# A change to a kernel

A Trainium2 kernel in Tile for eight cores. Each change is traced through the code before it is run; then its result is given, and at the end why.

## The inputs

From the reference program:

~~~python
D_MODEL = 2048
BATCH = 1
SEQ = 512
DEPTH = 1
CHUNK = 64
N_MIXERS = 2
EPS = 1e-6
SSM_EXPAND = 2
D_INNER = SSM_EXPAND * D_MODEL
SSM_HEADDIM = 64
SSM_HEADS = D_INNER // SSM_HEADDIM
SSM_GROUPS = 8
SSM_HEADS_PER_GROUP = SSM_HEADS // SSM_GROUPS
SSM_STATE = 128
SSM_CONV = 4
SSD_CHUNK = CHUNK
CONV_DIM = D_INNER + 2 * SSM_GROUPS * SSM_STATE
SSM_IN = D_INNER + CONV_DIM + SSM_HEADS
DT_MIN = 1e-3
DT_MAX = 1e-1
POOL_EXPAND = 2
D_POOL = POOL_EXPAND * D_MODEL
POOL_WINDOWS = (2, 4, 8, 16)
POOL_GROUPS = len(POOL_WINDOWS)
POOL_GROUP_DIM = D_POOL // POOL_GROUPS
kernel_name = "hybrid_ssd_multiscale_pool_trunk"
_drawn_inputs = setup_float32
def setup_float32(seed: int = 0) -> dict:
    key = jax.random.key(0)
    ks = jax.random.split(key, 20)
    n_a = (DEPTH + N_MIXERS - 1) // N_MIXERS
    n_b = DEPTH // N_MIXERS
    f32 = jnp.float32
    x = jax.random.normal(ks[0], (BATCH, SEQ, D_MODEL), f32)
    ln_g = 1.0 + 0.05 * jax.random.normal(ks[1], (DEPTH, D_MODEL), f32)
    final_g = 1.0 + 0.05 * jax.random.normal(ks[2], (D_MODEL,), f32)
    ssm_w_in = jax.random.normal(ks[3], (n_a, D_MODEL, SSM_IN), f32) * D_MODEL ** -0.5
    ssm_conv_w = jax.random.normal(ks[4], (n_a, SSM_CONV, CONV_DIM), f32) * SSM_CONV ** -0.5
    ssm_conv_b = 0.01 * jax.random.normal(ks[5], (n_a, CONV_DIM), f32)
    u_dt = jax.random.uniform(ks[6], (n_a, SSM_HEADS), f32)
    dt0 = jnp.exp(u_dt * (np.log(DT_MAX) - np.log(DT_MIN)) + np.log(DT_MIN))
    ssm_dt_bias = dt0 + jnp.log(-jnp.expm1(-dt0))
    ssm_a_log = jnp.log(jax.random.uniform(ks[7], (n_a, SSM_HEADS), f32, 1.0, 16.0))
    ssm_d = 1.0 + 0.1 * jax.random.normal(ks[8], (n_a, SSM_HEADS), f32)
    ssm_norm_g = 1.0 + 0.05 * jax.random.normal(ks[9], (n_a, D_INNER), f32)
    ssm_w_out = jax.random.normal(ks[10], (n_a, D_INNER, D_MODEL), f32) * D_INNER ** -0.5
    pool_w_in = jax.random.normal(ks[11], (n_b, D_MODEL, 2 * D_POOL), f32) * D_MODEL ** -0.5
    pool_w_group = jax.random.normal(ks[12], (n_b, POOL_GROUPS, POOL_GROUP_DIM, POOL_GROUP_DIM), f32) * POOL_GROUP_DIM ** -0.5
    pool_scale = 1.0 + 0.1 * jax.random.normal(ks[13], (n_b, D_POOL), f32)
    pool_w_out = jax.random.normal(ks[14], (n_b, D_POOL, D_MODEL), f32) * D_POOL ** -0.5
    return {"x": x, "ln_g": ln_g, "final_g": final_g,
            "ssm_w_in": ssm_w_in, "ssm_conv_w": ssm_conv_w, "ssm_conv_b": ssm_conv_b,
            "ssm_dt_bias": ssm_dt_bias, "ssm_a_log": ssm_a_log, "ssm_d": ssm_d,
            "ssm_norm_g": ssm_norm_g, "ssm_w_out": ssm_w_out,
            "pool_w_in": pool_w_in, "pool_w_group": pool_w_group,
            "pool_scale": pool_scale, "pool_w_out": pool_w_out}
def setup_float32(seed=0):
    import zlib
    import numpy as np
    out = dict(_drawn_inputs(seed))
    spreads = {}
    factors = {'ssm_conv_b': 5.767}
    for name, (base, spread) in spreads.items():
        noise = np.random.default_rng([zlib.crc32(name.encode()), seed]).standard_normal(out[name].shape)
        drawn = base * np.exp(spread * noise) if base else spread * noise
        out[name] = __import__('jax').numpy.asarray(drawn.astype(out[name].dtype))
    for name, factor in factors.items():
        out[name] = (out[name] * factor).astype(out[name].dtype)
    return out
def setup_inputs():
    return {k: jnp.asarray(v).astype(jnp.bfloat16) for k, v in setup_float32(0).items()}
~~~

## The kernel

This version passes the check below.

~~~python
from concourse import bass, mybir
BF = mybir.dt.bfloat16
F32 = mybir.dt.float32
ALU = mybir.AluOpType
ACTF = mybir.ActivationFunctionType
AX = mybir.AxisListType
EPS = 1e-6
D = 2048
T = 512
DI = 4096
KT = 16
W8 = ("core_a", "core_b", "hbm")
def input_shard_spec():
    return {
        "ssm_dt_bias": (None, W8),
        "ssm_a_log": (None, W8),
        "ssm_d": (None, W8),
        "ssm_norm_g": (None, W8),
        "ssm_w_out": (None, W8, None),
    }
def kernel(tc, ins, outs):
    nc = tc.nc
    out = outs[0]
    x = ins["x"]
    w_in = ins["ssm_w_in"]
    conv_w = ins["ssm_conv_w"]
    conv_b = ins["ssm_conv_b"]
    V, S, G, PE, SY = nc.vector, nc.scalar, nc.gpsimd, nc.tensor, nc.sync
    gpid = nc.gpsimd.partition_id()
    with tc.tile_pool(name="cst", bufs=1) as cst, \
         tc.tile_pool(name="wk", bufs=2) as wk, \
         tc.tile_pool(name="dram", bufs=1, space=bass.MemoryType.DRAM) as dram, \
         tc.tile_pool(name="ps", bufs=4, space=bass.MemoryType.PSUM) as ps:
        with tc.manual_schedule(engines={mybir.EngineType.PE, mybir.EngineType.Pool, mybir.EngineType.DVE, mybir.EngineType.Activation, mybir.EngineType.SP}):
            def sb(name, shape, dt=BF, tag=None):
                return cst.tile(shape, dt, name=name, tag=tag or name)
            def pA(name):
                return ps.tile([128, 512], F32, name=name, tag="A")
            def pB(name, shape=(128, 512), dt=F32):
                return ps.tile(list(shape), dt, name=name, tag="B")
            prow1 = sb("prow1", [16, 128])
            prow = sb("prow", [34, 128])
            hb = sb("hb", [128, 3, 8])
            xt = sb("xt", [128, 4, D], tag="t1")
            xv = x[0].rearrange("(a p) d -> p a d", p=128)
            wv = w_in[0].rearrange("(k p) n -> p k n", p=128)
            w_bc = sb("w_bc", [128, KT, 256])
            w_x = sb("w_x", [128, KT, 512], tag="t2")
            w_z = sb("w_z", [128, KT, 512])
            w_dt = sb("w_dt", [128, KT, 8])
            w_o = sb("w_o", [128, 4, D])
            S.dma_start(out=xt[:, :, 0:256], in_=xv[:, :, 0:256])
            SY.dma_start(out=prow1[:], in_=ins["ln_g"][0].rearrange("(k f) -> k f", f=128))
            pid = nc.sync.partition_id()
            def load_x(kg):
                SY.dma_start(out=xt[:, :, 512 * kg:512 * kg + 512], in_=xv[:, :, 512 * kg:512 * kg + 512])
            def load_wx(k0, k1):
                SY.dma_start(out=w_x[:, k0:k1, :], in_=wv[:, k0:k1, bass.ds(pid * 512 + 4096, 512)])
            load_wx(0, 2)
            SY.dma_start(out=xt[:, :, 256:512], in_=xv[:, :, 256:512])
            load_wx(2, 4)
            for kg in range(1, 4):
                load_x(kg)
                load_wx(4 * kg, 4 * kg + 4)
            for i, n in enumerate(("ssm_a_log", "ssm_dt_bias", "ssm_d")):
                SY.dma_start(out=hb[:, i, :], in_=ins[n][0:1, :].partition_broadcast(128))
            SY.dma_start(out=prow[30:34, :], in_=ins["ssm_norm_g"][0].rearrange("(k f) -> k f", f=128))
            SY.dma_start(out=w_dt[:], in_=wv[:, :, bass.ds(pid * 8 + 10240, 8)])
            for i in range(2):
                for kg in range(2):
                    ks = slice(8 * kg, 8 * kg + 8)
                    SY.dma_start(out=w_bc[:, ks, 128 * i:128 * i + 128],
                                 in_=wv[:, ks, bass.ds(pid * 128 + 8192 + 1024 * i, 128)])
            for kg in range(4):
                ks = slice(4 * kg, 4 * kg + 4)
                SY.dma_start(out=w_z[:, ks, :], in_=wv[:, ks, bass.ds(pid * 512, 512)])
            wov = ins["ssm_w_out"][0].rearrange("(k p) n -> p k n", p=128)
            for k in range(4):
                SY.dma_start(out=w_o[:, k, :], in_=wov[:, k, :])
            fg = sb("fg", [128, 256])
            xres = sb("xres", [128, 4, 256])
            for b in range(8):
                ps16, bs = slice(16 * b, 16 * b + 16), slice(256 * b, 256 * b + 256)
                SY.dma_start(out=fg[ps16, :], in_=ins["final_g"][bs].unsqueeze(0).partition_broadcast(16))
                SY.dma_start(out=xres[ps16, :, :],
                             in_=x[0].rearrange("(c q) d -> q c d", q=128)[bass.ds(pid * 16, 16), :, bs])
            ones = sb("ones", [128, 128])
            ident = sb("ident", [128, 128])
            U = sb("U", [128, 128])
            warm = sb("warm", [128, 512])
            V.memset(warm[:], 0.0)
            S.preload_act_table_set("natural_log_exp_and_others")
            G.memset(ones[:], 1.0)
            G.affine_select(out=ident[:], in_=ones[:], pattern=[[-1, 128]], compare_op=ALU.is_equal,
                            fill=0.0, base=0, channel_multiplier=1)
            for t in range(4):
                G.dma_start(out=prow[4 * t:4 * t + 4, :],
                            in_=conv_w[0, t, bass.ds(gpid * 512, 512)].rearrange("(k f) -> k f", f=128))
            G.dma_start(out=prow[16:20, :], in_=conv_w[0, :, bass.ds(gpid * 128 + 4096, 128)])
            G.dma_start(out=prow[20:24, :], in_=conv_w[0, :, bass.ds(gpid * 128 + 5120, 128)])
            G.dma_start(out=prow[24:28, :], in_=conv_b[0, bass.ds(gpid * 512, 512)].rearrange("(k f) -> k f", f=128))
            G.dma_start(out=prow[28:29, :], in_=conv_b[0:1, bass.ds(gpid * 128 + 4096, 128)])
            G.dma_start(out=prow[29:30, :], in_=conv_b[0:1, bass.ds(gpid * 128 + 5120, 128)])
            G.affine_select(out=U[:], in_=ones[:], pattern=[[1, 128]], compare_op=ALU.is_ge,
                            fill=0.0, base=0, channel_multiplier=-1)
            Ls = sb("Ls", [128, 128])
            G.affine_select(out=Ls[:], in_=ones[:], pattern=[[-1, 128]], compare_op=ALU.is_gt,
                            fill=0.0, base=0, channel_multiplier=1)
            epsc = sb("epsc", [128, 1], F32)
            G.memset(epsc[:], EPS)
            sel = sb("sel", [128, 2, 16])
            selz = sb("selz", [128, 3, 16])
            s16 = sb("s16", [128, 16], F32)
            comb = sb("comb", [128, 8, 16], F32)
            def consts():
                V.tensor_reduce(out=s16[:], in_=ident[:].rearrange("q (r p) -> q p r", p=16), axis=AX.X, op=ALU.add)
                V.memset(selz[:], 0.0)
                V.tensor_copy(sel[:, 0, :], s16[:])
                V.tensor_copy(sel[:, 1, :], s16[:])
                V.tensor_copy(selz[:, 1, :], s16[:])
                V.tensor_scalar(comb[:, 0, :], s16[:], 1.0 / D, None, ALU.mult)
                V.tensor_copy(comb[:, 1:8, :], comb[:, 0:1, :].to_broadcast([128, 7, 16]))
            wps = pB("wps")
            for _ in range(5):
                PE.matmul(wps[:], warm[:, 0:128], warm[:], start=True, stop=True)
            p1 = pB("p1", (128, 16), BF)
            PE.transpose(p1[:], prow1[:], ident[0:16, 0:16])
            lng = sb("lng", [128, 16], F32)
            V.tensor_copy(lng[:], p1[:])
            for _ in range(1):
                PE.matmul(wps[:], warm[:, 0:128], warm[:], start=True, stop=True)
            def taps(i):
                if i < 4:
                    return [cwh[:, 4 * t + i:4 * t + i + 1] for t in range(4)], cwh[:, 24 + i:25 + i]
                o = 16 + 4 * (i - 4)
                return [cwh[:, o + t:o + t + 1] for t in range(4)], cwh[:, 28 + i - 4:29 + i - 4]
            hT = sb("hT", [128, KT, T])
            accs = [pA("accx") for _ in range(4)]
            ssq = sb("ssq", [128, 4, 4], F32)
            xsq = sb("xsq", [128, 512], BF)
            xsq2 = sb("xsq2", [128, 512], BF)
            def stats(kg):
                for a in range(4):
                    xa = xt[:, a, 512 * kg:512 * kg + 512]
                    if a % 2 == 0:
                        S.activation(xsq[:], xa, ACTF.Square, accum_out=ssq[:, a, kg:kg + 1])
                    else:
                        V.scalar_tensor_tensor(xsq2[:], xa, 1.0, xa, ALU.mult, ALU.mult,
                                               accum_out=ssq[:, a, kg:kg + 1])
            pc = sb("pc", [128, 34], F32)
            cwh = sb("cwh", [128, 30], F32)
            rhl = sb("rhl", [128, 2, 4])
            rb_ps = pB("rb_ps")
            def rstd_bcast():
                for a in range(4):
                    for i in range(2):
                        PE.matmul(rb_ps[:, 128 * a:128 * a + 128], rhl[:, i, a:a + 1].to_broadcast([128, 128]), ident[:],
                                  start=(i == 0), stop=(i == 1))
            rstd = sb("rstd", [128, 4], F32)
            rstd_b = sb("rstd_b", [128, T], F32)
            rstd_h = sb("rstd_h", [128, T], F32)
            def xT(k):
                tp = pB("tp", (128, 512), BF)
                for a in range(4):
                    PE.transpose(tp[:, 128 * a:128 * a + 128], xt[:, a, 128 * k:128 * k + 128], ident[:])
                if k % 2 == 1:
                    S.activation(hT[:, k, :], tp[:], ACTF.Copy, scale=lng[:, k:k + 1])
                else:
                    V.tensor_scalar(hT[:, k, :], tp[:], lng[:, k:k + 1], None, ALU.mult)
            def xmm(k, i):
                PE.matmul(accs[i][:], w_x[:, k, 128 * i:128 * i + 128], hT[:, k, :], start=(k == 0), stop=(k == KT - 1))
            def token_rstd():
                V.tensor_reduce(out=rstd[:], in_=ssq[:], axis=AX.X, op=ALU.add)
                S.activation(rstd[:], rstd[:], ACTF.Ln, scale=1.0 / D, bias=epsc[:])
                S.activation(rstd[:], rstd[:], ACTF.Exp, scale=-0.5)
                V.tensor_copy(rhl[:, 0, :], rstd[:])
                V.tensor_tensor(rhl[:, 1, :], rstd[:], rhl[:, 0, :], ALU.subtract)
            hbf = sb("hbf", [128, 3, 8], F32)
            aneg = sb("aneg", [128, 8], F32)
            Dc = sb("Dc", [128, 4], F32)
            def params():
                pp = pB("pp", (128, 34), BF)
                PE.transpose(pp[:], prow[:], ident[0:34, 0:34])
                V.tensor_copy(pc[:], pp[:])
                V.tensor_scalar(cwh[:], pc[:, 0:30], 0.5, None, ALU.mult)
                V.tensor_copy(hbf[:], hb[:])
                S.activation(aneg[:], hbf[:, 0, :], ACTF.Exp)
                V.tensor_scalar(aneg[:], aneg[:], -1.0, None, ALU.mult)
                for h in range(2):
                    V.tensor_copy(Dc[64 * h:64 * h + 64, :], hbf[64 * h:64 * h + 64, 2, h::2])
            lead = {0: [0, 1], 1: [2, 3], 3: [4], 4: [5], 5: [6], 6: [7, 8], 7: [9], 8: [10, 11], 9: [12], 10: [13, 14], 11: [15]}
            for k in range(12):
                for t in lead.get(k, []):
                    xT(t)
                for i in range(4):
                    xmm(k, i)
                if k in (3, 5, 7, 9):
                    stats((k - 3) // 2)
                if k == 4:
                    consts()
                if k == 8:
                    params()
                if k == 10:
                    token_rstd()
            rstd_bcast()
            V.tensor_copy(rstd_b[:], rb_ps[:])
            for k in range(12, 16):
                xmm(k, 0)
            xs = [sb(f"xs{i}", [128, T]) for i in range(6)]
            xsD = sb("xsD", [128, 4, T])
            class Conv:
                def __init__(self, i):
                    self.i = i
                    self.w, self.b = taps(i)
                def xr(self, acc):
                    self.x = wk.tile([128, T + 4], BF, name="xr")
                    V.memset(self.x[:, 0:3], 0.0)
                    V.tensor_tensor(self.x[:, 3:3 + T], acc[:], rstd_b[:], ALU.mult)
                    self.t0 = wk.tile([128, T], F32, name="t0")
                    S.activation(self.t0[:], self.x[:, 0:T], ACTF.Identity, bias=self.b, scale=self.w[0])
                def s(self, t):
                    V.scalar_tensor_tensor(self.t0[:], self.x[:, t:t + T], self.w[t], self.t0[:], ALU.mult, ALU.add)
                def th(self):
                    self.h = wk.tile([128, T], F32, name="th")
                    S.activation(self.h[:], self.t0[:], ACTF.Tanh)
                def fin(self):
                    V.scalar_tensor_tensor(xs[self.i][:], self.h[:], 1.0, self.t0[:], ALU.add, ALU.mult)
                def skip(self):
                    S.activation(xsD[:, self.i, :], xs[self.i][:], ACTF.Copy, scale=Dc[:, self.i:self.i + 1])
            cx = [Conv(i) for i in range(4)]
            cB, cC = Conv(4), Conv(5)
            Bm, Cm = xs[4], xs[5]
            cx[0].xr(accs[0])
            dps = pB("dps", (128, 4, 8))
            for c in range(4):
                for k in range(KT):
                    PE.matmul(dps[:, c, :], hT[:, k, 128 * c:128 * c + 128], w_dt[:, k, :],
                              start=(k == 0), stop=(k == KT - 1))
            d1 = sb("d1", [128, 4, 8], F32)
            d2 = sb("d2", [128, 4, 8], F32)
            dtv = sb("dtv", [128, 4, 8], F32)
            abf = sb("abf", [128, 4, 8])
            cx[0].s(1)
            V.tensor_tensor(d1[:], dps[:], rstd[:].unsqueeze(2).to_broadcast([128, 4, 8]), ALU.mult)
            V.tensor_tensor(d1[:], d1[:], hbf[:, 1, :].unsqueeze(1).to_broadcast([128, 4, 8]), ALU.add)
            V.scalar_tensor_tensor(d2[:], d1[:], -1.0, d1[:], ALU.mult, ALU.min)
            S.activation(d2[:], d2[:], ACTF.Exp)
            S.activation(d2[:], d2[:], ACTF.Ln, bias=1.0)
            cx[0].s(2)
            V.scalar_tensor_tensor(dtv[:], d1[:], 0.0, d2[:], ALU.max, ALU.add)
            for k in range(12, 16):
                xmm(k, 1)
            cx[0].s(3)
            V.tensor_tensor(abf[:], dtv[:], aneg[:].unsqueeze(1).to_broadcast([128, 4, 8]), ALU.mult)
            cx[0].th()
            cx[1].xr(accs[1])
            for k in range(12, 16):
                xmm(k, 2)
            cx[2].xr(accs[2])
            cx[0].fin()
            for k in range(12, 16):
                xmm(k, 3)
            ewl = sb("ewl", [128, 2, 4, 8], F32)
            wts = sb("wts", [128, 6, 8], F32)
            cbm = sb("cbm", [128, 4, 128])
            Bt = sb("Bt", [128, 4, 128])
            Wl = [sb(f"Wl{c}", [128, 8, 128]) for c in range(3)]
            def decay_pre1():
                for c in range(3):
                    G.tensor_tensor(Wl[c][:], Ls[:].unsqueeze(1).to_broadcast([128, 8, 128]),
                                    abf[:, c, :].unsqueeze(2).to_broadcast([128, 8, 128]), ALU.mult)
            ecr = sb("ecr", [24, 128])
            ecd = dram.tile([24, 128], BF, name="ecd")
            ec = sb("ec", [128, 24 * 128])
            cst32 = sb("cst32", [24, 128], F32)
            cs3 = sb("cs3", [128, 8], F32)
            csd = dram.tile([8, 128], F32, name="csd")
            csb = sb("csb", [128, 8 * 128], F32)
            def decay_cs():
                cps = pB("cps", (128, 3, 32))
                ab32 = abf[:].rearrange("p c r -> p (c r)")
                PE.matmul(cps[:, 0, :], Ls[:], ab32, start=True, stop=True)
                PE.matmul(cps[:, 1, :], ones[:], ab32, start=True, stop=True)
                PE.matmul(cps[:, 2, :], U[:], ab32, start=True, stop=True)
                cst = pB("cst", (24, 128))
                PE.matmul(cst[:], abf[:, 1:4, :].rearrange("p c r -> p (c r)"), U[:], start=True, stop=True)
                S.activation(ewl[:].rearrange("p a c r -> p a (c r)"), cps[:, 0:2, :], ACTF.Exp)
                S.activation(ecr[:], cst[:], ACTF.Exp)
                S.copy(cst32[:], cst[:])
                S.copy(cs3[:], cps[:, 2, 24:32])
                SY.dma_start(out=ecd[:, :], in_=ecr[:])
                SY.dma_start(out=csd[:, :], in_=cst32[16:24, :])
                SY.dma_start(out=ec[:], in_=ecd[:, :].rearrange("r l -> (r l)").unsqueeze(0).partition_broadcast(128))
                SY.dma_start(out=csb[:], in_=csd[:, :].rearrange("r l -> (r l)").unsqueeze(0).partition_broadcast(128))
            def decay3():
                decs[3] = sb("dec3", [128, 8, 128])
                for r in range(8):
                    V.tensor_scalar(csb[:, 128 * r:128 * r + 128], csb[:, 128 * r:128 * r + 128], cs3[:, r:r + 1], 0.0,
                                    ALU.subtract, ALU.min)
                S.activation(decs[3][:].rearrange("p r l -> p (r l)"), csb[:], ACTF.Exp)
            def state_weights():
                V.tensor_copy(wts[:, 0, :], ewl[:, 0, 0, :])
                V.tensor_copy(wts[:, 2, :], ewl[:, 0, 1, :])
                V.tensor_copy(wts[:, 5, :], ewl[:, 0, 2, :])
                V.tensor_tensor(wts[:, 1, :], ewl[:, 0, 0, :], ewl[:, 1, 1, :], ALU.mult)
                V.tensor_tensor(wts[:, 3:5, :], wts[:, 1:3, :], ewl[:, 1, 2:3, :].to_broadcast([128, 2, 8]), ALU.mult)
            def decay_pre2():
                cbp = pB("cbp", (128, 4, 128))
                for c in range(4):
                    sl = slice(128 * c, 128 * c + 128)
                    PE.matmul(cbp[:, c, :], Bm[:, sl], Cm[:, sl], start=True, stop=True)
                btp = pB("btp", (128, 4, 128), BF)
                for c in range(4):
                    PE.transpose(btp[:, c, :], Bm[:, 128 * c:128 * c + 128], ident[:])
                S.copy(Bt[:], btp[:])
                V.tensor_tensor(cbm[:], cbp[:], U[:].unsqueeze(1).to_broadcast([128, 4, 128]), ALU.mult)
            M = [sb(f"M{c}", [128, 8, 128]) for c in range(4)]
            Ce = [None] + [sb(f"Ce{c}", [128, 8, 128]) for c in range(1, 4)]
            decs = {}
            def decayA(c, h):
                if h == 0:
                    decs[c] = sb(f"dec{c}", [128, 8, 128])
                hs = slice(4 * h, 4 * h + 4)
                sg = pB("sg", (128, 4, 128))
                for q in range(4):
                    PE.matmul(sg[:, q, :], Wl[c][:, 4 * h + q, :], U[:], start=True, stop=True)
                S.activation(decs[c][:, hs, :], sg[:], ACTF.Exp)
            def decayM(c, eng=G):
                eng.tensor_tensor(M[c][:], decs[c][:], cbm[:, c, :].unsqueeze(1).to_broadcast([128, 8, 128]), ALU.mult)
            def decayB(c, eng=V):
                eng.tensor_tensor(Ce[c][:], ec[:, 1024 * (c - 1):1024 * c].rearrange("p (r l) -> p r l", r=8),
                                Cm[:, 128 * c:128 * c + 128].unsqueeze(1).to_broadcast([128, 8, 128]), ALU.mult)
            xdt = sb("xdt", [128, 4, 4, 128])
            xdw = sb("xdw", [128, 6, 4, 128])
            def xpose(i):
                xp = pB("xp", (128, 4, 2, 64), BF)
                for c in range(4):
                    PE.transpose(xp[:, c].rearrange("p h d -> p (h d)"), xs[i][:, 128 * c:128 * c + 128], ident[:])
                V.tensor_tensor(xdt[:, :, i, :].rearrange("p c (h d) -> p c h d", h=2), xp[:],
                                dtv[:, :, 2 * i:2 * i + 2].unsqueeze(3).to_broadcast([128, 4, 2, 64]), ALU.mult)
                for v, n in ((0, 1), (1, 2), (3, 3)):
                    G.tensor_tensor(xdw[:, v:v + n, i, :].rearrange("p c (h d) -> p c h d", h=2),
                                    xdt[:, 0:n, i, :].rearrange("p c (h d) -> p c h d", h=2),
                                    wts[:, v:v + n, 2 * i:2 * i + 2].unsqueeze(3).to_broadcast([128, n, 2, 64]), ALU.mult)
            def proj(w, i, name, alloc, mid={}):
                acc = alloc(name)
                for k in range(KT):
                    if k in mid:
                        mid[k]()
                    PE.matmul(acc[:], w[:, k, 128 * i:128 * i + 128], hT[:, k, :], start=(k == 0), stop=(k == KT - 1))
                return acc
            def zproj(c, mid={}):
                acc = pA("accz")
                sl = slice(128 * c, 128 * c + 128)
                for i in range(4):
                    for k in range(KT):
                        if (i, k) in mid:
                            mid[i, k]()
                        PE.matmul(acc[:, 128 * i:128 * i + 128], w_z[:, k, 128 * i:128 * i + 128], hT[:, k, sl],
                                  start=(k == 0), stop=(k == KT - 1))
                return acc
            us = [sb(f"us{c}", [128, 4, 128]) for c in range(4)]
            sq = [sb(f"sq{c}", [128, 4, 128]) for c in range(4)]
            sz = sb("sz", [128, 4, 4, 128])
            zt = {}
            def gate_zA(c, acc):
                zr = wk.tile([128, 4, 128], BF, name="zr")
                V.tensor_tensor(zr[:], acc[:].rearrange("p (i l) -> p i l", i=4),
                                rstd_h[:, 128 * c:128 * c + 128].unsqueeze(1).to_broadcast([128, 4, 128]), ALU.mult)
                zt[c] = zr
                if c < 3:
                    gate_zT(c)
            def gate_zT(c):
                th = wk.tile([128, 4, 128], BF, name="zth")
                S.activation(th[:], zt[c][:], ACTF.Tanh)
                zt[c] = zt[c], th
            def gate_zB(c):
                zr, th = zt[c]
                V.scalar_tensor_tensor(sz[:, c], th[:], 1.0, zr[:], ALU.add, ALU.mult)
            Sb = [None] + [sb(f"Sb{c}", [128, 8, 64]) for c in range(1, 4)]
            def states():
                v = 0
                for c in range(1, 4):
                    up = pB("up")
                    for e in range(c):
                        PE.matmul(up[:], Bt[:, e, :], xdw[:, v].rearrange("p a b -> p (a b)"), start=(e == 0), stop=(e == c - 1))
                        v += 1
                    S.copy(Sb[c][:].rearrange("p r d -> p (r d)"), up[:])
            def ychunk(c):
                yp = pA("yp")
                for i in range(4):
                    for h in range(2):
                        r = 2 * i + h
                        o = yp[64 * h:64 * h + 64, 128 * i:128 * i + 128]
                        PE.matmul(o, xdt[:, c, i, 64 * h:64 * h + 64], M[c][:, r, :], start=True, stop=(c == 0))
                        if c > 0:
                            PE.matmul(o, Sb[c][:, r, :], Ce[c][:, r, :], start=False, stop=True)
                yD = wk.tile([128, 4, 128], BF, name="yD")
                sl = slice(128 * c, 128 * c + 128)
                V.tensor_tensor(yD[:], yp[:].rearrange("p (i l) -> p i l", i=4), xsD[:, :, sl], ALU.add)
                yDs[c] = yD
            yDs = {}
            def gate_y(c):
                V.tensor_tensor(us[c][:], yDs[c][:], sz[:, c], ALU.mult)
                S.activation(sq[c][:], us[c][:], ACTF.Square)
            def pair(a, b, t):
                a.s(t)
                b.s(t)
            wb = [w_bc[:, :, 128 * i:128 * i + 128] for i in range(2)]
            decay_pre1()
            G.tensor_scalar(w_o[:, 0, :], w_o[:, 0, :], pc[:, 30:31], None, ALU.mult)
            pair(cx[1], cx[2], 1)
            aB = proj(wb[0], 0, "accbc", pA, {8: decay_cs})
            cx[0].skip()
            cx[1].s(2)
            state_weights()
            cx[2].s(2)
            decayA(0, 0)
            cx[1].s(3)
            cx[1].th()
            cx[2].s(3)
            cx[2].th()
            cx[1].fin()
            cB.xr(aB)
            cx[2].fin()
            cx[3].xr(accs[3])
            def m1():
                decayA(0, 1)
            def m2():
                decayA(1, 0)
                cx[1].skip()
                pair(cB, cx[3], 1)
            aC = proj(wb[1], 0, "accbc", pA, {4: m1, 10: m2})
            xpose(0)
            pair(cB, cx[3], 2)
            def m3():
                decayA(1, 1)
                S.mul(rstd_h[:], rstd_b[:], 0.5)
            def m4():
                xpose(1)
                cB.s(3)
                cB.th()
                cx[3].s(3)
                cx[3].th()
                cC.xr(aC)
            def m5():
                decayA(2, 0)
                cB.fin()
                cx[3].fin()
                cx[2].skip()
                cC.s(1)
            z0 = zproj(0, {(0, 12): m3, (1, 12): m4, (3, 0): m5})
            xpose(2)
            cC.s(2)
            cC.s(3)
            cC.th()
            gate_zA(0, z0)
            cC.fin()
            def m6():
                decayA(2, 1)
                cx[3].skip()
            def m7():
                xpose(3)
                gate_zB(0)
            def m8():
                decay_pre2()
                decayM(0, V)
                decayM(1)
                decayB(2, G)
                decayM(2)
            z1 = zproj(1, {(1, 0): m6, (2, 4): m7})
            gate_zA(1, z1)
            def m9():
                V.tensor_scalar(w_o[:, 3, :], w_o[:, 3, :], pc[:, 33:34], None, ALU.mult)
            def m10():
                V.tensor_scalar(w_o[:, 2, :], w_o[:, 2, :], pc[:, 32:33], None, ALU.mult)
                for h in range(2):
                    hs = slice(1024 * h, 1024 * h + 1024)
                    S.activation(w_o[:, 1, hs], w_o[:, 1, hs], ACTF.Copy, scale=pc[:, 31:32])
            z2 = zproj(2, {(1, 0): m8, (1, 12): m9, (2, 12): m10})
            ychunk(0)
            gate_y(0)
            decayB(1)
            gate_zA(2, z2)
            gate_zB(1)
            states()
            gate_zB(2)
            decayB(3)
            S.preload_act_table_set("natural_log_exp_and_others")
            WD = D + 2
            recv = sb("recv", [128, 4, WD], tag="t2")
            every = sb("every", [128, 4, D], tag="t1")
            ssg = sb("ssg", [128, 4, 8], F32)
            fins = [sb(f"fin{c}", [128, 256]) for c in range(4)]
            with tc.collective(replica_groups=[list(range(8))],
                               shared_outs=[recv[:], every[:], ssg[:]], sems=16) as cc:
                selv = sel[:].rearrange("q a b -> q (a b)")
                selh = [selz[:, 1:3, :].rearrange("q a b -> q (a b)"), selz[:, 0:2, :].rearrange("q a b -> q (a b)")]
                pts = {}
                fs = {}
                incs = {}
                def send(c, lo, hi, last):
                    inc = cc.remote_dma_broadcast_einops(recv[:, c, lo:hi], pts[c][:, lo:hi], remote_sem=cc.sems[8 if c == 3 and last else c],
                                                         rearrange="R (S p) f -> S (R p) f")
                    if c == 3 and last:
                        cc.wait_inc(cc.sems[8], inc, acquire=[recv[:, c, lo:hi]])
                        return
                    incs[c] = incs.get(c, 0) + inc
                    if last:
                        cc.wait_inc(cc.sems[c], incs[c], acquire=[recv[:, c, 0:D] if c == 3 else recv[:, c, :]])
                def outproj(c, n, hook=None, hook2=None):
                    if n == 0:
                        pts[c] = wk.tile([128, WD], BF, name="pt")
                    pt = pts[c]
                    if n == (1 if c == 3 else 2):
                        sp = pB("sp", (128, 1))
                        for k in range(4):
                            PE.matmul(sp[:], sq[c][:, k, :], ones[:, 0:1], start=(k == 0), stop=(k == 3))
                        V.tensor_copy(pt[:, D:D + 1], sp[:])
                        V.tensor_tensor(pt[:, D + 1:D + 2], sp[:], pt[:, D:D + 1], ALU.subtract)
                    if c == 3 and n == 3:
                        for h in range(2):
                            op = pA("op")
                            cs_ = slice(1536 + 256 * h, 1792 + 256 * h)
                            for k in range(4):
                                PE.matmul(op[:, 0:256], us[c][:, k, :], w_o[:, k, cs_], start=(k == 0), stop=(k == 3))
                            if h == 0:
                                hook()
                            (S.copy if h == 0 else V.tensor_copy)(pt[:, cs_], op[:, 0:256])
                        hook2()
                    else:
                        op = pA("op")
                        for k in range(4):
                            PE.matmul(op[:], us[c][:, k, :], w_o[:, k, 512 * n:512 * n + 512], start=(k == 0), stop=(k == 3))
                            if k == 1 and hook:
                                hook()
                        (S.copy if n % 2 == 0 else V.tensor_copy)(pt[:, 512 * n:512 * n + 512], op[:])
                    if n == 1:
                        send(c, 0, 1024, False)
                        if c == 3:
                            inc = cc.remote_dma_broadcast_einops(recv[:, c, D:D + 2], pt[:, D:D + 2], remote_sem=cc.sems[4],
                                                                 rearrange="R (S p) f -> S (R p) f")
                            cc.wait_inc(cc.sems[4], inc, acquire=[recv[:, c, D:D + 2]])
                    if c == 3 and n == 2:
                        send(c, 1024, 1536, False)
                        cc.wait_inc(cc.sems[c], incs[c], acquire=[recv[:, c, 0:1536]])
                    if n == 3:
                        send(c, 1536 if c == 3 else 1024, D if c == 3 else WD, True)
                def row_scale(c):
                    s_ = pB("s_", (128, 4))
                    for j in range(4):
                        for i in range(2):
                            PE.matmul(s_[32 * j:32 * j + 32, 0:1], selv, recv[:, c, D + i:D + i + 1],
                                      start=(i == 0), stop=(i == 1))
                    sr = wk.tile([128, 1], F32, name="sr")
                    S.activation(sr[:], s_[:, 0:1], ACTF.Ln, scale=1.0 / DI, bias=epsc[:])
                    S.activation(sr[:], sr[:], ACTF.Exp, scale=-0.5)
                    return sr
                def gathered(c, ts, js=range(4)):
                    for t in ts:
                        for h in range(2):
                            for j in js:
                                lo = 512 * j + 256 * h
                                PE.matmul(t[32 * j:32 * j + 32, :], selh[h], recv[:, c, lo:lo + 256], start=(h == 0), stop=(h == 1))
                ob = sb("ob", [128, 2, D], tag="hT")
                late_t = {}
                def late(c, sr, f, ps=slice(0, 128)):
                    if c not in late_t:
                        late_t[c] = wk.tile([128, 1], F32, name="ssum"), wk.tile([128, 256], F32, name="rr")
                    ssum, rr = late_t[c]
                    def p0():
                        V.scalar_tensor_tensor(rr[ps, :], f[ps, :], sr[ps, :], xres[ps, c, :], ALU.mult, ALU.add)
                    def p1():
                        S.activation(xsq[ps, 0:256], rr[ps, :], ACTF.Square, accum_out=ssum[ps, :])
                        V.tensor_tensor(fins[c][ps, :], rr[ps, :], fg[ps, :], ALU.mult)
                    def rows(j0, j1, m):
                        ev = every[:, c, 512 * j0:512 * j1]
                        inc = cc.remote_dma_broadcast_einops(ev, fins[c][32 * j0:32 * j1, :], remote_sem=cc.sems[m],
                                                             repeat="R (b p) f -> S (R p) (b f)", sizes={"b": 2 * (j1 - j0)})
                        cc.wait_inc(cc.sems[m], inc, acquire=[ev])
                    def sums():
                        inc = cc.remote_dma_broadcast_einops(ssg[:, c, :], ssum[:], remote_sem=cc.sems[9 + c],
                                                             repeat="R (b p) f -> S (R p) (b f)", sizes={"b": 8})
                        cc.wait_inc(cc.sems[9 + c], inc, acquire=[ssg[:, c, :]])
                    return p0, p1, rows, sums
                def early(c, sr, f):
                    ssum = wk.tile([128, 1], F32, name="ssum")
                    rr = wk.tile([128, 256], F32, name="rr")
                    rg = wk.tile([128, 256], BF, name="rg")
                    V.scalar_tensor_tensor(rr[:], f[:], sr[:], xres[:, c, :], ALU.mult, ALU.add)
                    S.activation(xsq[:, 0:256], rr[:], ACTF.Square, accum_out=ssum[:])
                    V.tensor_tensor(rg[:], rr[:], fg[:], ALU.mult)
                    return ssum, rg
                def early_out(c, ssum, rg):
                    s2 = pB("s2", (128, 1))
                    PE.matmul(s2[:], comb[:].rearrange("q a b -> q (a b)"), ssum[:], start=True, stop=True)
                    rs = wk.tile([128, 1], F32, name="rs")
                    S.activation(rs[:], s2[:], ACTF.Ln, bias=epsc[:])
                    S.activation(rs[:], rs[:], ACTF.Exp, scale=-0.5)
                    V.tensor_scalar(fins[c][:], rg[:], rs[:], None, ALU.mult)
                    inc = cc.remote_dma_broadcast_einops(every[:, c, :], fins[c][:], remote_sem=cc.sems[5 + c],
                                                         repeat="R (b p) f -> S (R p) (b f)", sizes={"b": 8})
                    cc.wait_inc(cc.sems[5 + c], inc, acquire=[every[:, c, :]])
                    for j in range(4):
                        js = slice(512 * j, 512 * j + 512)
                        SY.dma_start(out=out[0, 128 * c:128 * c + 128, js], in_=every[:, c, js])
                def row_norm(c):
                    rs = wk.tile([128, 1], F32, name="rs")
                    V.tensor_reduce(out=rs[:], in_=ssg[:, c, :], axis=AX.X, op=ALU.add)
                    S.activation(rs[:], rs[:], ACTF.Ln, scale=1.0 / D, bias=epsc[:])
                    S.activation(rs[:], rs[:], ACTF.Exp, scale=-0.5)
                    return rs
                def scale_rows(c, rs, j):
                    js = slice(512 * j, 512 * j + 512)
                    V.tensor_scalar(ob[:, c % 2, js], every[:, c, js], rs[:], None, ALU.mult)
                def store(c, j0, j1):
                    js = slice(512 * j0, 512 * j1)
                    SY.dma_start(out=out[0, 128 * c:128 * c + 128, js], in_=ob[:, c % 2, js])
                def y(c):
                    ychunk(c)
                    gate_y(c)
                def comb_hook(c):
                    sr = row_scale(c)
                    f = pB("f", (128, 256))
                    gathered(c, (f,))
                    held = early(c, sr, f)
                    return lambda: early_out(c, *held)
                outproj(0, 0)
                outproj(0, 1, lambda: y(1))
                outproj(0, 2)
                outproj(0, 3)
                outproj(1, 0)
                decay3()
                outproj(1, 1, lambda: y(2))
                outproj(1, 2)
                outproj(1, 3)
                held = {}
                def first(c):
                    held[c] = comb_hook(c)
                z3 = zproj(3, {(0, 4): lambda: first(0), (1, 12): lambda: (held[0](), decayM(3, V)), (2, 6): lambda: first(1)})
                gate_zA(3, z3)
                outproj(2, 0, lambda: held[1]())
                gate_zT(3)
                S.preload_act_table_set("natural_log_exp_and_others")
                outproj(2, 1)
                ychunk(3)
                outproj(2, 2)
                gate_zB(3)
                gate_y(3)
                outproj(2, 3)
                outproj(3, 0)
                outproj(3, 1)
                outproj(3, 2)
                sr2 = row_scale(2)
                f2 = pB("f", (128, 256))
                gathered(2, (f2,))
                parts2 = late(2, sr2, f2)
                outproj(3, 3, lambda: parts2[0](), lambda: parts2[1]())
                parts2[3]()
                parts2[2](0, 2, 7)
                parts2[2](2, 4, 15)
                sr3 = row_scale(3)
                f3 = pB("f", (128, 256))
                gathered(3, (f3,), range(3))
                parts3 = late(3, sr3, f3, slice(0, 96))
                f4 = pB("f", (128, 256))
                gathered(3, (f4,), (3,))
                parts4 = late(3, sr3, f4, slice(96, 128))
                parts3[0]()
                parts3[1]()
                parts3[2](0, 2, 13)
                rs2 = row_norm(2)
                parts4[0]()
                scale_rows(2, rs2, 0)
                store(2, 0, 1)
                parts4[1]()
                parts4[3]()
                parts4[2](2, 4, 14)
                scale_rows(2, rs2, 1)
                store(2, 1, 2)
                scale_rows(2, rs2, 2)
                store(2, 2, 3)
                rs3 = row_norm(3)
                scale_rows(2, rs2, 3)
                store(2, 3, 4)
                for j in range(2):
                    scale_rows(3, rs3, j)
                    store(3, j, j + 1)
                scale_rows(3, rs3, 2)
                scale_rows(3, rs3, 3)
                store(3, 2, 4)
~~~

## The check

Each version is built for the chip and then run in the instruction-level simulator with its race detector on. The run must end, and the outputs must be finite and agree with the reference within bounds. A version can fail by a data race, a semaphore race, a deadlock, NaN or inf, wrong values, a read of memory that it has not written, or a refusal by the build. The simulator fills memory that was never written with NaN and refuses most reads of bytes that still belong to an earlier tile. Tile gives a tile its slot at its first write; tiles of one tag take their slots in the order in which the code first writes them, while other ready work may be reordered; a deadlock over slots is found when the kernel is built.

## Change 1, to the kernel above

~~~diff
--- before.py
+++ after.py
@@ -264,18 +264,18 @@
             wts = sb("wts", [128, 6, 8], F32)
             cbm = sb("cbm", [128, 4, 128])
             Bt = sb("Bt", [128, 4, 128])
-            Wl = [sb(f"Wl{c}", [128, 8, 128]) for c in range(3)]
+            Wl = [sb(f"Wl{c}", [128, 8, 128]) for c in range(2)]
             def decay_pre1():
-                for c in range(3):
+                for c in range(2):
                     G.tensor_tensor(Wl[c][:], Ls[:].unsqueeze(1).to_broadcast([128, 8, 128]),
                                     abf[:, c, :].unsqueeze(2).to_broadcast([128, 8, 128]), ALU.mult)
             ecr = sb("ecr", [24, 128])
             ecd = dram.tile([24, 128], BF, name="ecd")
             ec = sb("ec", [128, 24 * 128])
             cst32 = sb("cst32", [24, 128], F32)
-            cs3 = sb("cs3", [128, 8], F32)
-            csd = dram.tile([8, 128], F32, name="csd")
-            csb = sb("csb", [128, 8 * 128], F32)
+            cs3 = sb("cs3", [128, 16], F32)
+            csd = dram.tile([16, 128], F32, name="csd")
+            csb = sb("csb", [128, 16 * 128], F32)
             def decay_cs():
                 cps = pB("cps", (128, 3, 32))
                 ab32 = abf[:].rearrange("p c r -> p (c r)")
@@ -287,17 +287,18 @@
                 S.activation(ewl[:].rearrange("p a c r -> p a (c r)"), cps[:, 0:2, :], ACTF.Exp)
                 S.activation(ecr[:], cst[:], ACTF.Exp)
                 S.copy(cst32[:], cst[:])
-                S.copy(cs3[:], cps[:, 2, 24:32])
+                S.copy(cs3[:], cps[:, 2, 16:32])
                 SY.dma_start(out=ecd[:, :], in_=ecr[:])
-                SY.dma_start(out=csd[:, :], in_=cst32[16:24, :])
+                SY.dma_start(out=csd[:, :], in_=cst32[8:24, :])
                 SY.dma_start(out=ec[:], in_=ecd[:, :].rearrange("r l -> (r l)").unsqueeze(0).partition_broadcast(128))
                 SY.dma_start(out=csb[:], in_=csd[:, :].rearrange("r l -> (r l)").unsqueeze(0).partition_broadcast(128))
-            def decay3():
-                decs[3] = sb("dec3", [128, 8, 128])
-                for r in range(8):
-                    V.tensor_scalar(csb[:, 128 * r:128 * r + 128], csb[:, 128 * r:128 * r + 128], cs3[:, r:r + 1], 0.0,
-                                    ALU.subtract, ALU.min)
-                S.activation(decs[3][:].rearrange("p r l -> p (r l)"), csb[:], ACTF.Exp)
+            def decayS(c, eng):
+                for r in range(8 * c - 16, 8 * c - 8):
+                    eng.tensor_scalar(csb[:, 128 * r:128 * r + 128], csb[:, 128 * r:128 * r + 128], cs3[:, r:r + 1], 0.0,
+                                      ALU.subtract, ALU.min)
+            def decayE(c):
+                decs[c] = sb(f"dec{c}", [128, 8, 128])
+                S.activation(decs[c][:].rearrange("p r l -> p (r l)"), csb[:, 1024 * (c - 2):1024 * (c - 1)], ACTF.Exp)
             def state_weights():
                 V.tensor_copy(wts[:, 0, :], ewl[:, 0, 0, :])
                 V.tensor_copy(wts[:, 2, :], ewl[:, 0, 1, :])
@@ -444,26 +445,26 @@
                 cx[3].th()
                 cC.xr(aC)
             def m5():
-                decayA(2, 0)
                 cB.fin()
                 cx[3].fin()
                 cx[2].skip()
                 cC.s(1)
             z0 = zproj(0, {(0, 12): m3, (1, 12): m4, (3, 0): m5})
             xpose(2)
+            decayS(2, G)
             cC.s(2)
             cC.s(3)
             cC.th()
             gate_zA(0, z0)
             cC.fin()
             def m6():
-                decayA(2, 1)
                 cx[3].skip()
             def m7():
                 xpose(3)
                 gate_zB(0)
             def m8():
                 decay_pre2()
+                decayE(2)
                 decayM(0, V)
                 decayM(1)
                 decayB(2, G)
@@ -481,9 +482,9 @@
             ychunk(0)
             gate_y(0)
             decayB(1)
+            states()
             gate_zA(2, z2)
             gate_zB(1)
-            states()
             gate_zB(2)
             decayB(3)
             S.preload_act_table_set("natural_log_exp_and_others")
@@ -630,7 +631,8 @@
                 outproj(0, 2)
                 outproj(0, 3)
                 outproj(1, 0)
-                decay3()
+                decayS(3, V)
+                decayE(3)
                 outproj(1, 1, lambda: y(2))
                 outproj(1, 2)
                 outproj(1, 3)
~~~

### Trace

1. The diff, hunk by hunk.
   - `Wl` and the loop in `decay_pre1` go from 3 chunks to 2, so tile `Wl2` disappears.
   - `cs3` grows to [128,16] F32, `csd` to [16,128] in DRAM, and `csb` to [128,2048] F32.
   - `decay_cs` copies `cps[:, 2, 16:32]` and sends `cst32[8:24, :]`.
   - `decay3` becomes `decayS(c, eng)` and `decayE(c)`.
   - Both `decayA(2, ·)` calls leave `m5` and `m6`, taking two PSUM tag "B" tiles with them. `decayS(2, G)` follows `xpose(2)`, and `decayE(2)` enters `m8`.
   - `states()` moves ahead of `gate_zA(2, z2)`.
   - `decayS(3, V)` and `decayE(3)` replace `decay3()`.

2. Do the indices of the new cumulative sums agree? `ab32` is laid out as 8c+r, so columns 16:32 of `cps[:, 2]` are chunks 2 and 3. `cst` takes `abf[:, 1:4]`, so rows 0–7, 8–15 and 16–23 are chunks 1, 2 and 3. Rows 8:24 are therefore chunks 2 and 3 as well. `csd` has 16 rows of 128, which is 2048 values, matching `csb`. For c=2, r runs 0..7 and the Exp reads columns 0:1024. For c=3, r runs 8..15 and the Exp reads 1024:2048. The first trip r=0 pairs chunk 2 head 0 on both sides, r=7 chunk 2 head 7, and r=15 chunk 3 head 7. All agree.

3. Is the formula that of `decayA`? `Wl[q,m] = [q>m] a[q]`, and multiplying by `U` gives cs(l) − cs(m) for l ≥ m. The new path computes `csb − cs3` = cs(l) − cs(p), with `min 0.0`. Where l < p the result is exp(0) = 1, and `cbm` is zero there through `U`. `decayM(2)` multiplies by `cbm`, so M[2] is the same up to rounding.

4. Who uses what was removed? The calls left are `decayA(0,0)`, `(0,1)`, `(1,0)` and `(1,1)`, which read only `Wl[0]` and `Wl[1]`. `decs[2]` is now created in `decayE(2)`, which `m8` calls before `decayM(2)`. No dangling name remains.

5. Can the cross-engine order lock? On Pool: the `xdw` products of `xpose(2)`, eight `tensor_scalar`, the products of `xpose(3)`, `decayM(1)`, `decayB(2, G)`, `decayM(2)`. The eight need `cs3` and the broadcast of `csb`, both issued in `decay_cs` during `aB`. ACT's `decayE(2)` needs only those eight and stands after `S.copy(Bt...)`. `decayM(2)` then waits for ACT. No arrow points back.

6. Tag "B" now runs xp0, sg11, xp1, xp2, xp3, cbp, btp, up1, up2, up3. With four slots, cbp waits for sg11, btp for xp1, up1 for xp2, up2 for xp3 and up3 for cbp. Their readers are V's `xpose` products, ACT's Exp, and V's `cbm` product. V reaches `cbm` after `gate_zA(1, z1)`, whose matmuls precede z2. No reader waits on a later PE instruction, so this closes.

7. Does moving `states()` matter? Its only non-PE work is `S.copy(Sb[c]...)`. On ACT these copies now precede the Tanh of chunk 2. They need `Bt` and `xdw`, complete from `xpose(3)` on Pool. PE order is unchanged, and `z2` in tag "A" is still read by V afterwards. There is no cycle.

8. Are the new operands legal? `csb` and `cs3` lie in SBUF, so the Trainium skill's rule that GpSimd cannot touch PSUM (PSUM — Partial Sum Buffer) is kept. The F32 [128,1] scalar has a precedent in `G.tensor_scalar(w_o...)`. The Trainium skill does not give a limit on the two-operation form on Pool.

9. Space. Growth in `cst` per partition: `csb` +4096, `cs3` +32, `Wl2` −2048, which is +2080 bytes. Is the total close? The old `cst` in bytes:
   - `prow1`, `prow`, `hb`: 560. Tag t1: 16384. `w_bc`: 8192. Tag t2 (`recv`): 16400. `w_z`: 16384. `w_dt`: 256. `w_o`: 16384. Subtotal 74560.
   - `fg`, `xres`: 2560. `ones`, `ident`, `U`, `Ls`, `warm`: 2048. `epsc`, `sel`, `selz`, `s16`, `comb`: 740. `lng`: 64. `hT`: 16384. Subtotal 96356.
   - `ssq`, `xsq`, `xsq2`: 2112. `pc`, `cwh`, `rhl`, `rstd`: 288. `rstd_b`, `rstd_h`: 4096. `hbf`, `aneg`, `Dc`: 144. `xs`: 6144. `xsD`: 4096. `d1`, `d2`, `dtv`, `abf`, `ewl`, `wts`: 896. Subtotal 114132.
   - `cbm`, `Bt`: 2048. `Wl`: 6144. `ecr`: 256. `ec`: 6144. `cst32`: 512. `cs3`, `csb`: 4128. `M`: 8192. `Ce`: 6144. `dec0`–`dec3`: 8192. Subtotal 155892.
   - `xdt`: 4096. `xdw`: 6144. `us`, `sq`, `sz`: 12288. `Sb`: 3072. `ssg`: 128. `fin`: 2048. Subtotal 183668.

10. Pool `wk`, two slots per tag: `xr` 1032, `t0` 2048, `th` 2048, `zr` 1024, `zth` 1024, `yD` 1024, `pt` 4100, `rr` 1024, `rg` 512, and `sr`, `ssum`, `rs` 12. That is 13848 before one check: 1032+4096+3072+4100+1536+12 = 13848. Doubled, 27696. Old total: 183668 + 27696 = 211364.

11. The limit: the Trainium skill's SBUF page gives 224 KiB active less 16 KiB of DMA-descriptor scratch, about 208 KiB, which is 212992 bytes. The old kernel has 1628 bytes left and fits, consistent with its passing. The new total is 211364 + 2080 = 213444, which is 452 bytes over. Padding slots to 32 bytes per partition adds about 400 to both: the old total is still under the limit, the new one about 870 over.

12. Could sharing relieve it? `dec2` has its own tag before and after, and `csb`, `ec` and the remaining `Wl` keep separate tags in the `bufs=1` pool. `csd` is in DRAM and frees nothing. The only tile removed is `Wl2`, already subtracted. The overflow stands unless the usable size is somewhat above 208 KiB, which the word "about" leaves slightly open.

13. Weighing: the arithmetic, ordering and PSUM rotation all close. The one finding is SBUF space, met at build time on every schedule, before any simulation. The forecast is a refusal for lack of space, with the remaining doubt resting on a margin of under 1 KiB.

Verdict before the run: the build refuses it (chance of passing: 23 in 100).

### Result

The version was refused by the build.

~~~text
ValueError: Not enough space for pool "wk" with 27.3125 kb per partition, max_allocated=0 in MemoryType.SB. There was 26.3125 kb per partition left
Pool allocated at kernel.py:38
~~~

## Trying a fix

Steps 9 to 11 found this: the grown `csb` and `cs3` outweigh the removed `Wl2`, so `wk` asks for 27.3125 kb where 26.3125 kb is left. The repair must free 1 kb per partition; `dec2` and `dec3` can take the slots of the dead, equally sized `Wl0` and `Wl1`.

~~~diff
--- before.py
+++ after.py
@@ -298,5 +298,5 @@
                                       ALU.subtract, ALU.min)
             def decayE(c):
-                decs[c] = sb(f"dec{c}", [128, 8, 128])
+                decs[c] = sb(f"dec{c}", [128, 8, 128], tag=f"Wl{c - 2}")
                 S.activation(decs[c][:].rearrange("p r l -> p (r l)"), csb[:, 1024 * (c - 2):1024 * (c - 1)], ACTF.Exp)
             def state_weights():
~~~

Two 2048-byte tags vanish, so 4 kb is freed against 1 kb missing. `Wl0` is last read in `m1` and `Wl1` in `m3`; both come before the Exp of `decayE(2)` and `decayE(3)`, which first write the new tiles, so the slot waits close. The risk left is what the refusal hid: the Pool `tensor_scalar` with subtract and min, and the new order around `states()`. Both look sound in the code. Chance of passing: 88 in 100.

The patched version passed the check.

The patched version passed the check; it was not run on a chip. The patch cures the fault for the check: two 2048-byte tags fewer turn the 1 kb shortage into 3 kb of room. It gives up no part of the change, and ACT's earlier Exps in `decayA` already wait for the matmuls that read `Wl0` and `Wl1`. By the arithmetic, sharing the slot of `dec2` alone would also fit, but no run tested that.

## Why change 1 failed

The deciding rule is in the message: a pool must fit into what the pools before it leave per partition, and both slots of every `wk` tag count. Before the change a reserve of 1056 bytes protected the kernel, which is the 2080-byte growth less the 1024 bytes missing. Any growth of `cst` beyond that reserve is refused, however the instructions are ordered.

On a chip. The build refuses this version, so no program exists and nothing reaches a chip.

The trace in hindsight. The forecast was right. Steps 9 to 11 decided it by adding up the pools. Step 11 is false in "The old kernel has 1628 bytes left": the 1024-byte shortage and the 2080-byte growth put the reserve at 1056. Its "452 bytes over" and "about 870 over" are too small for the same reason. The printed tiles give 140 bytes of padding in `cst` and 272 in `wk`; the other 160 of the 572 bytes between 1628 and 1056 are explained by no printed tile, and the limit of 208 KiB is itself given only as "about". Step 13 is false in "a margin of under 1 KiB": the shortage is exactly 1024 bytes. Step 12's doubt whether the limit lies far enough above 208 KiB is settled: the space left was too small. It looked for relief only in the tags as written; the patched version shows that `dec2` and `dec3` can share the slots of the dead `Wl` tiles. The doubt in step 8 about the two-operation form on Pool is answered for the check by the patched version, which keeps those lines.

To carry over. When a change enlarges an SBUF tile, add up all SBUF pools per partition with 32-byte padding and every slot counted, and set the growth against the remaining reserve; here 2080 bytes met 1056.
